# A change to a kernel

A Trainium2 kernel in Tile for eight cores. Each change is traced through the code before it is run; then its result is given, and at the end why.

## The inputs

From the reference program:

~~~python
D_MODEL = 2048
BATCH = 1
SEQ = 512
DEPTH = 1
CONV_GROUPS = 8
CONV_WIDTH = D_MODEL // 2
CONV_K = 3
SGU_GROUPS = 8
SGU_WIDTH = D_MODEL // 2
SGU_GROUP_DIM = SGU_WIDTH // SGU_GROUPS
CHUNK = 128
N_BRANCH = 2
BRANCH_WIDTH = CONV_WIDTH
D_IN = 3 * CONV_WIDTH + 2 * SGU_WIDTH + N_BRANCH * D_MODEL
N_EXPERT_GROUPS = 4
EXPERTS_PER_GROUP = 8
N_EXPERTS = N_EXPERT_GROUPS * EXPERTS_PER_GROUP
TOP_K = 2
D_EXPERT = D_MODEL // 4
MOE_BLOCK = 128
EPS = 1e-6
kernel_name = "hybrid_conv_sgu_hmoe_block"
_drawn_inputs = setup_float32
def setup_float32(seed: int = 0) -> dict:
    key = jax.random.key(0)
    ks = jax.random.split(key, 24)
    def nrm(k, shape, scale):
        return jax.random.normal(k, shape, jnp.float32) * scale
    d = D_MODEL
    return {
        "x": nrm(ks[0], (BATCH, SEQ, d), 1.0),
        "norm1_g": 1.0 + nrm(ks[1], (DEPTH, d), 0.02),
        "w_in": nrm(ks[2], (DEPTH, d, D_IN), d ** -0.5),
        "b_gate": nrm(ks[3], (DEPTH, N_BRANCH * d), 0.02),
        "conv_w": nrm(ks[4], (DEPTH, CONV_K, CONV_WIDTH), CONV_K ** -0.5),
        "ln_v_g": 1.0 + nrm(ks[5], (DEPTH, SGU_WIDTH), 0.02),
        "ln_v_b": nrm(ks[6], (DEPTH, SGU_WIDTH), 0.02),
        "sgu_w": nrm(ks[7], (DEPTH, SGU_GROUPS, CHUNK, CHUNK), CHUNK ** -0.5),
        "sgu_b": 1.0 + nrm(ks[8], (DEPTH, SGU_GROUPS, CHUNK), 0.02),
        "w_branch": nrm(ks[9], (DEPTH, N_BRANCH, BRANCH_WIDTH, d), BRANCH_WIDTH ** -0.5),
        "w_out": nrm(ks[10], (DEPTH, d, d), d ** -0.5),
        "norm2_g": 1.0 + nrm(ks[11], (DEPTH, d), 0.02),
        "router_g": nrm(ks[12], (DEPTH, d, N_EXPERT_GROUPS), d ** -0.5),
        "router_g_b": nrm(ks[13], (DEPTH, N_EXPERT_GROUPS), 0.01),
        "router_e": nrm(ks[14], (DEPTH, d, N_EXPERTS), d ** -0.5),
        "router_e_b": nrm(ks[15], (DEPTH, N_EXPERTS), 0.01),
        "w_gate": nrm(ks[16], (DEPTH, N_EXPERTS, d, D_EXPERT), d ** -0.5),
        "w_up": nrm(ks[17], (DEPTH, N_EXPERTS, d, D_EXPERT), d ** -0.5),
        "w_down": nrm(ks[18], (DEPTH, N_EXPERTS, D_EXPERT, d), D_EXPERT ** -0.5),
        "final_g": 1.0 + nrm(ks[19], (d,), 0.02),
    }
def setup_float32(seed=0):
    import zlib
    import numpy as np
    out = dict(_drawn_inputs(seed))
    spreads = {}
    factors = {'b_gate': 3.573,
     'ln_v_g': 18.981,
     'ln_v_b': 21.524,
     'sgu_b': 14.431,
     'router_g_b': 17.749,
     'router_e_b': 22.021,
     'final_g': 8.479,
     'norm2_g': 4.738}
    for name, (base, spread) in spreads.items():
        noise = np.random.default_rng([zlib.crc32(name.encode()), seed]).standard_normal(out[name].shape)
        drawn = base * np.exp(spread * noise) if base else spread * noise
        out[name] = __import__('jax').numpy.asarray(drawn.astype(out[name].dtype))
    for name, factor in factors.items():
        out[name] = (out[name] * factor).astype(out[name].dtype)
    return out
def setup_inputs():
    return {k: jnp.asarray(v).astype(jnp.bfloat16) for k, v in setup_float32(0).items()}
~~~

## The kernel

This version passes the check below. Parts that the changes do not touch are left out, as marked.

~~~python
import concourse.bass as bass
from concourse import mybir
from concourse.masks import make_identity
F32 = mybir.dt.float32
BF = mybir.dt.bfloat16
F16 = mybir.dt.float16
I32 = mybir.dt.int32
U32 = mybir.dt.uint32
AF = mybir.ActivationFunctionType
OP = mybir.AluOpType
AX = mybir.AxisListType
G = [list(range(8))]
KB = 1024
EPS = 1e-6
SC = 2.0 ** -6
ALL = ("core_a", "core_b", "hbm")
def input_shard_spec():
    return {
        "w_gate": (None, ALL, None, None),
        "w_up": (None, ALL, None, None),
        "w_down": (None, ALL, None, None),
        "w_branch": (None, None, None, ALL),
# ... lines 23 to 29 left out
def kernel(tc, ins, outs):
    nc = tc.nc
    pid = nc.partition_id()
    V, S, T, P = nc.vector, nc.scalar, nc.tensor, nc.gpsimd
    ybuf = nc.dram_tensor("ybuf", [33, 128, 256], BF)
    ZROW = 4096.0
    loads = []
    def load(out, in_, depth=3, eng=None, after=None):
        d = (eng or nc.sync).dma_start(out=out, in_=in_)
        if depth and len(loads) >= depth:
            tc.add_manual_dep(
                d.ins, loads[-depth].ins.name,
                mybir.DependencyInfo(mybir.DependencyClass.Sync, mybir.DependencyReason.DATA),
                reason="bound the loads in flight")
        if after is not None:
            tc.add_manual_dep(
                d.ins, after.ins.name,
                mybir.DependencyInfo(mybir.DependencyClass.Sync, mybir.DependencyReason.DATA),
                reason="leave the queues to the exchange")
        if depth:
            loads.append(d)
        return d
    win = ins["w_in"].rearrange("o (k p) n -> p (o k) n", p=128)
    with tc.sbuf_pool(name="big", bufs=1) as big, tc.sbuf_pool(name="cst", bufs=1) as cst, tc.psum_pool(name="psum", bufs=1) as pp:
        banks = [pp.tile([128, 512], F32, name="bank%d" % i) for i in range(8)]
        turn = {"ps": 0, "pst": 0}
        def ps():
            turn["ps"] += 1
            return banks[turn["ps"] % 6]
        def pst(dt):
            turn["pst"] += 1
            return banks[6 + turn["pst"] % 2][:, 0:256].bitcast(dt)
        def bt(name, shape, dt, off):
            return big.tile(shape, dt, name=name, offset=off)
        x_tok = bt("x_tok", [128, 4, 2048], BF, 0)
        y_all = bt("y_all", [128, 8, 2, 512], F16, 160 * KB)
        xnT = bt("xnT", [128, 16, 512], F16, 96 * KB)
        m_all = bt("m_all", [128, 8, 2, 512], F16, 112 * KB)
        def ct(name, shape, dt):
            return cst.tile(shape, dt, name=name)
        st_all = ct("st_all", [128, 8, 24], F32)
        lg_all = ct("lg_all", [128, 8, 148], F32)
# ... lines 72 to 81 left out
        xmine = bt("xmine", [128, 4, 256], BF, 92 * KB)
# ... lines 83 to 92 left out
        prt = ct("prt", [128, 148], F32)
        make_identity(nc, id32[:])
        V.tensor_copy(out=id16[:], in_=id32[:])
# ... lines 96 to 108 left out
        V.tensor_copy(out=idb[:], in_=id32[:])
# ... lines 110 to 112 left out
        xr = ins["x"].rearrange("o (t p) d -> p (o t) d", p=128)
        Y = nc.sync
# ... lines 115 to 120 left out
        for n in "uc":
            for q in range(2):
                load(wins[n][:, q * 8:(q + 1) * 8, :], win[:, q * 8:(q + 1) * 8, bass.ds(pid * 128 + offs[n], 128)])
        for r in range(2):
            Y.dma_start(out=rows[32 + 2 * r:34 + 2 * r, :],
                        in_=ins["b_gate"][0:1, bass.ds(pid * 256 + 2048 * r, 256)].rearrange("o (k p) -> (o k) p", p=128))
        Y.dma_start(out=rows[36:39, :], in_=ins["conv_w"].rearrange("o k p -> (o k) p"))
        Y.dma_start(out=wst[:], in_=ins["sgu_w"].rearrange("o g t s -> t (o g s)"))
        Y.dma_start(out=sgb[:], in_=ins["sgu_b"].rearrange("o g t -> o (g t)"))
        for n in "ab":
            for q in range(2):
                load(wins[n][:, q * 8:(q + 1) * 8, :], win[:, q * 8:(q + 1) * 8, bass.ds(pid * 128 + offs[n], 128)])
        Y.dma_start(out=lng[:], in_=ins["ln_v_g"].broadcast_to([128, 128]))
        Y.dma_start(out=lnb[:], in_=ins["ln_v_b"].broadcast_to([128, 128]))
        gw = []
        for r in range(2):
            w = bt("wing%d" % r, [128, 16, 256], BF, (64 + 8 * r) * KB)
            for q in range(2):
                load(w[:, q * 8:(q + 1) * 8, :], win[:, q * 8:(q + 1) * 8, bass.ds(pid * 256 + 5120 + 2048 * r, 256)])
            gw.append(w)
        w_br = bt("w_br", [128, 16, 256], BF, 80 * KB)
        for q in range(2):
            load(w_br[:, q * 8:(q + 1) * 8, :], ins["w_branch"][:, q].rearrange("o (k p) n -> p (o k) n", p=128))
        w_out = bt("w_out", [128, 16, 256], BF, 128 * KB)
        for q in range(2):
            load(w_out[:, q * 8:(q + 1) * 8, :], ins["w_out"].rearrange("o (k p) n -> p (o k) n", p=128)[:, q * 8:(q + 1) * 8, :])
        Y.dma_start(out=xmine[:], in_=xr[:, :, bass.ds(pid * 256, 256)])
        Y.dma_start(out=g2bc[:], in_=ins["norm2_g"][0:1, bass.ds(pid * 256, 256)].broadcast_to([128, 256]))
        Y.dma_start(out=rbias[:, 0:4], in_=ins["router_g_b"][0:1, :].broadcast_to([128, 4]))
        Y.dma_start(out=rbias[:, 4:36], in_=ins["router_e_b"][0:1, :].broadcast_to([128, 32]))
        Y.dma_start(out=rt[:, :, 0:4], in_=ins["router_g"][0, bass.ds(pid * 256, 256), :].rearrange("(k p) n -> p k n", p=128))
        Y.dma_start(out=rt[:, :, 4:36], in_=ins["router_e"][0, bass.ds(pid * 256, 256), :].rearrange("(k p) n -> p k n", p=128))
        Y.dma_start(out=fgbc[:], in_=ins["final_g"].rearrange("(o d) -> o d", o=1)[0:1, bass.ds(pid * 256, 256)].broadcast_to([128, 256]))
        if True:
            with tc.sbuf_pool(name="mix", bufs=1) as mx:
                def mt(name, shape, dt, bufs=1):
                    return mx.tile(shape, dt, name=name, tag=name, bufs=bufs)
                with tc.collective(replica_groups=G, shared_outs=[st_all[:], y_all[:], m_all[:]], sems=5) as cc:
                    V.memset(onesel[:], 1.0)
                    P.affine_select(out=onesel[:], in_=onesel[:], pattern=[[1, 8], [0, 128]], compare_op=OP.is_equal, fill=0.0, base=0, channel_multiplier=-1)
                    P.iota(tab[:], pattern=[[128, 32]], base=-1, channel_multiplier=0, allow_small_or_imprecise_dtypes=True)
                    V.memset(tab[:].rearrange("p (r l) -> p r l", l=4)[:, :, 3], 1e6)
                    def small_cols(r0, r1):
                        pt = pst(BF)
                        T.transpose(pt[:, 0:r1 - r0], rows[r0:r1, :], idb[r0:r1, r0:r1])
                        V.tensor_copy(out=cols[:, r0:r1], in_=pt[:, 0:r1 - r0])
# ... lines 167 to 170 left out
                    pv = ps()
                    def vmm(k):
                        T.matmul(pv[:], lhsT=wins["v"][:, k, :], rhs=xnT[:, k, :], start=(k == 0), stop=(k == 15))
                    for k in range(16):
                        p = pst(BF)
                        for t in range(4):
                            T.transpose(p[:, t * 128:(t + 1) * 128], x_tok[:, t, k * 128:(k + 1) * 128], idb[:])
                        V.tensor_scalar(xnT[:, k, :], p[:], cols[:, k:k + 1], None, op0=OP.mult)
                        if k >= 2:
                            vmm(k - 2)
# ... lines 181 to 185 left out
                    vmm(15)
                    def proj(w, c0=0):
                        p = ps()
                        for k in range(16):
                            T.matmul(p[:], lhsT=w[:, k, c0:c0 + 128], rhs=xnT[:, k, :], start=(k == 0), stop=(k == 15))
                        return p
                    V.tensor_reduce(out=ss[:], in_=ssc[:], axis=AX.X, op=OP.add)
                    V.tensor_scalar(ss[:], ss[:], 1.0 / 2048, EPS, op0=OP.mult, op1=OP.add)
                    P.tensor_tensor(out=ss[:], in0=ss[:], in1=nhalf[:], op=OP.pow)
                    diag = bt("diag", [128, 4, 128], F16, 144 * KB)
                    for t in range(4):
                        V.tensor_scalar(diag[:, t, :], id32[:], ss[:, t:t + 1], None, op0=OP.mult)
                    pu = proj(wins["u"])
                    prb = ps()
# ... lines 200 to 205 left out
                    V.tensor_tensor(out=tv[:], in0=pv[:], in1=rbc[:], op=OP.mult)
                    S.activation(out=gv[:], in_=tv[:], func=AF.Gelu_apprx_tanh)
                    gu = mt("gu", [128, 512], F32)
                    V.tensor_tensor(out=gu[:], in0=pu[:], in1=rbc[:], op=OP.mult)
                    S.activation(out=gu[:], in_=gu[:], func=AF.Gelu_apprx_tanh)
                    V.tensor_tensor(out=rbc2[:], in0=rbc[:], in1=rbc[:], op=OP.mult)
                    pc = proj(wins["c"])
                    pvt = pst(F16)
                    for t in range(4):
                        T.transpose(pvt[:, t * 128:(t + 1) * 128], gv[:, t * 128:(t + 1) * 128], id16[:])
                    small_cols(32, 39)
                    vt = mt("vt", [128, 4, 128], F32)
                    V.tensor_copy(out=vt[:].rearrange("p a b -> p (a b)"), in_=pvt)
                    st = mt("st", [128, 4, 6], F32)
                    for t in range(4):
                        V.bn_stats(out=st[:, t, :], in_=vt[:, t, :])
                    cc.remote_dma_broadcast_einops(st_all[:], st[:].rearrange("p a b -> p (a b)"), remote_sem=cc.sems[0], repeat="R p f -> S p R f")
                    cc.wait_inc(cc.sems[0], 16, acquire=[st_all[:]])
                    cpre = bt("cpre", [128, 512], F32, 152 * KB)
                    V.tensor_tensor(out=cpre[:], in0=pc[:], in1=rbc2[:], op=OP.mult)
# ... lines 226 to 229 left out
                    y = mt("y", [128, 2, 512], F16)
                    def send_y(r):
                        cc.remote_dma_broadcast_einops(y_all[:, :, r, :], y[:, r, :], remote_sem=cc.sems[1 + r], repeat="R p f -> S p R f")
                        cc.wait_inc(cc.sems[1 + r], 16, acquire=[y_all[:, :, r, :]])
                    pxa = proj(wins["a"])
                    xc = mt("xc", [128, 514], F32)
# ... lines 236 to 252 left out
                    V.tensor_tensor(out=vt[:], in0=vt[:], in1=lng[:].unsqueeze(1).broadcast_to([128, 4, 128]), op=OP.mult)
                    V.tensor_tensor(out=vh[:], in0=vt[:], in1=lnb[:].unsqueeze(1).broadcast_to([128, 4, 128]), op=OP.add)
                    V.scalar_tensor_tensor(y[:, 0, :], pb[:], SC, cv[:], op0=OP.mult, op1=OP.mult)
                    send_y(0)
                    gs = {}
                    def gate(d, r):
                        pg = proj(gw[r], d * 128)
                        g = bt("g%d%d" % (d, r), [128, 512], F16, (88 + 2 * d + r) * KB)
                        tg = mt("tg", [128, 512], F32, 2)
                        V.tensor_tensor(out=tg[:], in0=pg[:], in1=rbc[:], op=OP.mult)
                        S.activation(out=g[:], in_=tg[:], func=AF.Sigmoid, bias=cols[:, 32 + 2 * r + d:33 + 2 * r + d])
                        gs[d, r] = g
                    gate(0, 0)
                    pm = ps()
                    for t in range(4):
                        T.matmul(pm[:, t * 128:(t + 1) * 128], lhsT=vh[:, t, :], rhs=wsT[:], start=True, stop=False)
                        T.matmul(pm[:, t * 128:(t + 1) * 128], lhsT=ones_r[:], rhs=sgb[:], start=False, stop=True)
                    V.scalar_tensor_tensor(y[:, 1, :], pm[:], SC, gu[:], op0=OP.mult, op1=OP.mult)
                    send_y(1)
                    m = bt("m", [128, 2, 512], F16, 136 * KB)
                    for d in range(2):
                        for g in ([(0, 1), (1, 0)] if d == 0 else [(1, 1)]):
                            gate(*g)
                        tmp = []
                        for r in range(2):
                            pbr = ps()
                            for k in range(8):
                                T.matmul(pbr[:], lhsT=w_br[:, r * 8 + k, d * 128:(d + 1) * 128], rhs=y_all[:, k, r, :], start=(k == 0), stop=(k == 7))
                            tt = bt("br%d" % r, [128, 512], F32, (138 + 2 * r) * KB)
                            V.tensor_tensor(out=tt[:], in0=pbr[:], in1=gs[d, r][:], op=OP.mult)
                            tmp.append(tt)
                        V.tensor_tensor(out=m[:, d, :], in0=tmp[0][:], in1=tmp[1][:], op=OP.add)
                        cc.remote_dma_broadcast_einops(m_all[:, :, d, :], m[:, d, :], remote_sem=cc.sems[3 + d], repeat="R p f -> S p R f")
                        cc.wait_inc(cc.sems[3 + d], 16, acquire=[m_all[:, :, d, :]])
                    m_send = cc.last_trigger
                hTok = bt("hTok", [128, 8, 4, 256], BF, 160 * KB)
                with tc.collective(replica_groups=G, shared_outs=[lg_all[:], hTok[:]], sems=5) as cc:
                    V.tensor_scalar(xmine[:], xmine[:], SC, None, op0=OP.mult)
                    hg = bt("hg", [128, 4, 256], F16, 152 * KB)
                    hb = bt("hb", [128, 4, 256], BF, 154 * KB)
                    hgT = bt("hgT", [128, 2, 512], F16, 156 * KB)
                    jh = bt("jh", [128, 256], BF, 158 * KB)
                    pl = ps()
                    phs = [ps() for t in range(4)]
                    for d in range(2):
                        for t in range(4):
                            for r in range(8):
                                T.matmul(phs[t][:, 0:256], lhsT=m_all[:, r, d, t * 128:(t + 1) * 128], rhs=w_out[:, 2 * r + d, :], start=(d + r == 0), stop=(d + r == 8))
                    for t in range(4):
                        ph = phs[t]
                        V.tensor_tensor(out=h[:, t, :], in0=ph[:, 0:256], in1=xmine[:, t, :], op=OP.add)
                        V.tensor_tensor(out=hg[:, t, :], in0=h[:, t, :], in1=g2bc[:], op=OP.mult)
                        S.activation(out=jh[:], in_=h[:, t, :], func=AF.Square, accum_out=prt[:, 16 + t:17 + t])
                        pt = pst(F16)
                        for d in range(2):
                            T.transpose(pt[:, d * 128:(d + 1) * 128], hg[:, t, d * 128:(d + 1) * 128], id16[:])
                        S.copy(out=hgT[:, :, t * 128:(t + 1) * 128], in_=pt[:, 0:256].rearrange("p (d c) -> p d c", d=2))
                        V.tensor_copy(out=hb[:, t, :], in_=hg[:, t, :])
                        for d in range(2):
                            T.matmul(pl[:, t * 36:(t + 1) * 36], lhsT=hgT[:, d, t * 128:(t + 1) * 128], rhs=rt[:, d, :], start=(d == 0), stop=(d == 1))
                        if t == 3:
                            plv = pl[:, 0:144].rearrange("p (t n) -> p t n", n=36)
                            V.tensor_copy(out=prt[:, 20:148].rearrange("p (t n) -> p t n", n=32), in_=plv[:, :, 4:36])
                            S.copy(out=prt[:, 0:16].rearrange("p (t n) -> p t n", n=4), in_=plv[:, :, 0:4])
                            cc.remote_dma_broadcast_einops(lg_all[:], prt[:], remote_sem=cc.sems[0], repeat="R p f -> S p R f")
                            cc.wait_inc(cc.sems[0], 16, acquire=[lg_all[:]])
                        cc.remote_dma_broadcast_einops(hTok[:, :, t, :], hb[:, t, :], remote_sem=cc.sems[1 + t], repeat="R p f -> S p R f")
                        cc.wait_inc(cc.sems[1 + t], 16, acquire=[hTok[:, :, t, :]])
                    last_send = cc.last_trigger
        order.__exit__(None, None, None)
        wg, wu, wd = [], [], []
        for e in range(4):
            o = 48 * KB * (e % 3)
            a = bt("wg%d" % e, [128, 16, 512], BF, o)
            b = bt("wu%d" % e, [128, 16, 512], BF, o + 16 * KB)
            c = bt("wd%d" % e, [128, 4, 2048], BF, o + 32 * KB)
            for w, n in ((a, "w_gate"), (b, "w_up")):
                src = ins[n][0, e].rearrange("(k p) n -> p k n", p=128)
                for q in range(4):
                    load(w[:, q * 4:(q + 1) * 4, :], src[:, q * 4:(q + 1) * 4, :],
                         after=None if e == 0 else m_send if e == 1 and n == "w_gate" else last_send)
            src = ins["w_down"][0, e].rearrange("(k p) n -> p k n", p=128)
            for q in range(4):
                load(c[:, :, q * 512:(q + 1) * 512], src[:, :, q * 512:(q + 1) * 512], after=last_send if e else None)
            wg.append(a), wu.append(b), wd.append(c)
        fin = bt("fin", [128, 8, 4, 129], F32, 48 * KB)
        y3 = bt("y3", [128, 8, 256], BF, 168 * KB)
        with tc.sbuf_pool(name="moe", bufs=1) as mo:
            def mt(name, shape, dt, bufs=1):
                return mo.tile(shape, dt, name=name, tag=name, bufs=bufs)
            order = tc.manual_schedule(engines={mybir.EngineType.DVE, mybir.EngineType.PE})
            order.__enter__()
            lg = mt("lg", [128, 148], F32)
            lgr = lg_all[:].rearrange("p r f -> p f r")
            V.tensor_reduce(out=lg[:, 0:20], in_=lgr[:, 0:20, :], axis=AX.X, op=OP.add)
            rstd = mt("rstd", [128, 4], F32)
            V.tensor_scalar(rstd[:], lg[:, 16:20], 1.0 / 2048, EPS * SC * SC, op0=OP.mult, op1=OP.add)
            P.tensor_tensor(out=rstd[:], in0=rstd[:], in1=nhalf[:], op=OP.pow)
            V.tensor_reduce(out=lg[:, 20:148], in_=lgr[:, 20:148, :], axis=AX.X, op=OP.add)
            Lg = lg[:, 0:16].rearrange("p (t n) -> p t n", n=4)
            Le = lg[:, 20:148].rearrange("p (t n) -> p t n", n=32)
            V.tensor_tensor(out=Lg, in0=Lg, in1=rstd[:].unsqueeze(2).broadcast_to([128, 4, 4]), op=OP.mult)
            V.tensor_tensor(out=Le, in0=Le, in1=rstd[:].unsqueeze(2).broadcast_to([128, 4, 32]), op=OP.mult)
            V.tensor_tensor(out=Lg, in0=Lg, in1=rbias[:, 0:4].unsqueeze(1).broadcast_to([128, 4, 4]), op=OP.add)
            V.tensor_tensor(out=Le, in0=Le, in1=rbias[:, 4:36].unsqueeze(1).broadcast_to([128, 4, 32]), op=OP.add)
            gm = mt("gm", [128, 4], F32)
            V.tensor_reduce(out=gm[:], in_=Lg, axis=AX.X, op=OP.max)
# ... lines 360 to 379 left out
            M = mt("M", [128, 4, 32], BF)
# ... lines 381 to 393 left out
            r1 = mt("r1", [128, 4, 4], F32)
            V.tensor_tensor(out=r1[:], in0=pk[:, 0:4, bass.ds(pid * 4, 4)], in1=M[:, :, bass.ds(pid * 4, 4)], op=OP.mult)
            sel = mt("sel", [128, 4, 4, 128], BF)
            def build_sel(e):
                for t in range(4):
                    V.tensor_scalar(sel[:, e, t, :], iota128[:], r1[:, t, e:e + 1], rstd[:, t:t + 1], op0=OP.is_equal, op1=OP.mult)
# ... lines 400 to 402 left out
            build_sel(1)
            order.__exit__(None, None, None)
            with tc.collective(replica_groups=G, shared_outs=[ybuf[:]], sems=3) as cc:
                order = tc.manual_schedule(engines={mybir.EngineType.PE})
# ... lines 407 to 409 left out
                pdn = banks[6:8]
                xs, srs = {}, {}
                def select(e):
                    rn = T.value_load(cnti[0:1, e:e + 1], min_val=1, max_val=128)
                    sr = T.shape_register(e)
                    T.move_shape([sr], [[(1, rn)]])
                    srs[e] = sr
                    xs[e] = bt("xsel%d" % e, [128, 16, 128], BF, (144 + 4 * (e % 2)) * KB)
                    for q in range(4):
                        for k4 in range(4):
                            k = q * 4 + k4
                            for t in range(4):
                                T.matmul(psel[q][:, k4, :].shape_from_register(sr), lhsT=hTok[:, k // 2, t, (k % 2) * 128:(k % 2 + 1) * 128],
                                         rhs=sel[:, e, t, :].shape_from_register(sr), start=(t == 0), stop=(t == 3))
                        (V.tensor_copy if q % 2 else S.copy)(out=xs[e][:, q * 4:(q + 1) * 4, :], in_=psel[q])
                hTs = {}
                def gate_up(e):
                    sr = srs[e]
                    for w, p in ((wg, pgu[0]), (wu, pgu[1])):
                        for j in range(4):
                            for k in range(16):
                                T.matmul(p[:, j, :].shape_from_register(sr), lhsT=w[e][:, k, j * 128:(j + 1) * 128],
                                         rhs=xs[e][:, k, :].shape_from_register(sr), start=(k == 0), stop=(k == 15))
                    sg = mt("sg", [128, 4, 128], BF)
                    hTs[e] = mt("hT", [128, 4, 128], BF, 2)
                    S.activation(out=sg[:], in_=pgu[0], func=AF.Silu)
                    V.tensor_tensor(out=hTs[e][:], in0=pgu[1], in1=sg[:], op=OP.mult)
                def down(e):
                    ye = bt("ye%d" % e, [128, 4, 512], BF, (152 if e < 2 else 160) * KB + 4 * KB * (e % 2))
                    for n in range(4):
                        p = pdn[n % 2]
                        for j in range(4):
                            T.matmul(p[:], lhsT=hTs[e][:, j, :], rhs=wd[e][:, j, n * 512:(n + 1) * 512], start=(j == 0), stop=(j == 3))
                        if n % 2:
                            V.tensor_scalar(ye[:, n, :], p[:], ws[:, e:e + 1], None, op0=OP.mult)
                        else:
                            S.activation(out=ye[:, n, :], in_=p[:], func=AF.Copy, scale=ws[:, e:e + 1])
                    src = ye[:].rearrange("p a (b c) -> p (a b) c", c=256)
                    if e < 3:
                        dst = ybuf[0:32].rearrange("(r l) p c -> r l p c", l=4)[:, e]
                        cc.remote_dma_broadcast_einops(dst, src, remote_sem=cc.sems[e], rearrange="R p S c -> S R p c")
                        cc.wait_inc(cc.sems[e], 16, acquire=[dst])
                    else:
                        cc.remote_dma_broadcast_einops(y3[:], src, remote_sem=cc.sems[0], rearrange="R p S c -> S p R c")
                        cc.wait_inc(cc.sems[0], 16, acquire=[y3[:]])
                select(0)
                gwt = mt("gwt", [128, 4], F32)
                w1 = mt("w1", [128, 4], F32)
                w2 = mt("w2", [128, 4], F32)
                S.activation(out=ex[:], in_=ex[:], func=AF.Exp)
                V.tensor_reduce(out=gwt[:], in_=ex[:], axis=AX.X, op=OP.add)
                V.reciprocal(out=gwt[:], in_=gwt[:])
                V.tensor_tensor(out=w2[:], in0=top[:, :, 1], in1=top[:, :, 0], op=OP.subtract)
                S.activation(out=w2[:], in_=w2[:], func=AF.Exp)
                V.tensor_scalar(w1[:], w2[:], 1.0, None, op0=OP.add)
                V.reciprocal(out=w1[:], in_=w1[:])
                V.scalar_tensor_tensor(w1[:], w1[:], SC, gwt[:], op0=OP.mult, op1=OP.mult)
                V.reciprocal(out=gwt[:], in_=rstd[:])
                V.tensor_tensor(out=w1[:], in0=w1[:], in1=gwt[:], op=OP.mult)
                V.tensor_tensor(out=w2[:], in0=w2[:], in1=w1[:], op=OP.mult)
                W = mt("W", [128, 4, 4], F32)
                W2 = mt("W2", [128, 4, 4], F32)
                Wb = mt("Wb", [128, 4, 4], BF)
                own = bass.ds(pid * 4, 4)
                V.tensor_tensor(out=W[:], in0=Mj[0][:, :, own], in1=w1[:].unsqueeze(2).broadcast_to([128, 4, 4]), op=OP.mult)
                V.tensor_tensor(out=W2[:], in0=Mj[1][:, :, own], in1=w2[:].unsqueeze(2).broadcast_to([128, 4, 4]), op=OP.mult)
                V.tensor_tensor(out=Wb[:], in0=W[:], in1=W2[:], op=OP.add)
                for e in (2, 3):
                    build_sel(e)
                select(1)
                gate_up(0)
                pw = banks[6][:, 0:4]
                for e in range(4):
                    for t in range(4):
                        T.matmul(pw[:, e:e + 1], lhsT=sel[:, e, t, :], rhs=Wb[:, t, e:e + 1], start=(t == 0), stop=(t == 3))
                ws = mt("ws", [128, 4], F32)
                V.tensor_copy(out=ws[:], in_=pw)
                down(0)
                select(2)
                gate_up(1)
                down(1)
                select(3)
                rowi = mt("rowi", [128, 4, 2], U32)
                tm = mt("tm", [128, 4, 32], F32)
                ro = mt("ro", [128, 4], F32)
                hi = mt("hi", [128, 4], F32)
                zt = mt("zt", [128, 256], BF)
                P.memset(zt[:], 0.0)
                P.dma_start(out=ybuf[32], in_=zt[:])
                for j in range(2):
                    V.tensor_tensor(out=tm[:], in0=Mj[j][:], in1=rk[:, 0:4, :], op=OP.mult)
                    V.tensor_reduce(out=ro[:], in_=tm[:], axis=AX.X, op=OP.add)
                    V.tensor_scalar(hi[:], ro[:], 128.5, 1e6, op0=OP.is_ge, op1=OP.mult)
                    V.tensor_tensor(out=ro[:], in0=ro[:], in1=hi[:], op=OP.add)
                    V.tensor_tensor(out=tm[:], in0=Mj[j][:], in1=tab[:].unsqueeze(1).broadcast_to([128, 4, 32]), op=OP.mult)
                    V.tensor_reduce(out=hi[:], in_=tm[:], axis=AX.X, op=OP.add)
                    V.tensor_tensor(out=ro[:], in0=ro[:], in1=hi[:], op=OP.add)
                    V.tensor_scalar(rowi[:, :, j], ro[:], ZROW, None, op0=OP.min)
                r3 = mt("r3", [128, 4, 8], F16)
                wave3 = lambda a: a.rearrange("p t (r l) -> p t r l", l=4)[:, :, :, 3]
                V.tensor_tensor(out=r3[:], in0=wave3(rk[:, 0:4, :]), in1=wave3(M[:]), op=OP.mult)
                pr = banks[6][:, 0:256].bitcast(F16)
                for t in range(4):
                    T.transpose(pr[0:8, t * 128:(t + 1) * 128], r3[:, t, :], id16[:])
                rT = mt("rT", [8, 512], F16)
                V.tensor_copy(out=rT[:], in_=pr[0:8, :])
                oneh = bt("oneh", [128, 8, 512], BF, 152 * KB)
                gate_up(2)
                for r in range(8):
                    p = banks[r % 4]
                    T.matmul(p[:], lhsT=onesel[:, r, :], rhs=rT[:], start=True, stop=True)
                    V.tensor_scalar(oneh[:, r, :], p[:], iotap[:, 0:1], None, op0=OP.is_equal)
                down(2)
                order.__exit__(None, None, None)
            with tc.collective(replica_groups=G, shared_outs=[y3[:], fin[:]], sems=5) as cc:
                order = tc.manual_schedule(engines={mybir.EngineType.PE})
                order.__enter__()
                gate_up(3)
                gt = [[bt("gt%d%d" % (t, j), [128, 256], BF, 172 * KB + 512 * (2 * t + j)) for j in range(2)] for t in range(4)]
                yrows = ybuf[:].rearrange("a p f -> (a p) f")
                for t in range(4):
                    for j in range(2):
                        P.indirect_dma_start(out=gt[t][j][:], out_offset=None, in_=yrows,
                                             in_offset=bass.IndirectOffsetOnAxis(ap=rowi[:, t, j:j + 1], axis=0))
                        V.tensor_tensor(out=h[:, t, :], in0=h[:, t, :], in1=gt[t][j][:], op=OP.add)
                down(3)
                fout = bt("fout", [128, 4, 129], F32, 90 * KB)
                jk = mt("jk", [128, 256], BF)
                sq = mt("sq", [128, 4], F32)
                rs = mt("rs", [128, 4], F32)
                o = bt("o", [128, 4, 8, 256], BF, 72 * KB)
                orr = outs[0].rearrange("o (t p) d -> p (o t) d", p=128)
                for t in range(4):
                    p = banks[t]
                    for r in range(8):
                        T.matmul(p[:, 0:256], lhsT=oneh[:, r, t * 128:(t + 1) * 128], rhs=y3[:, r, :], start=(r == 0), stop=(r == 7))
                    V.tensor_tensor(out=h[:, t, :], in0=p[:, 0:256], in1=h[:, t, :], op=OP.add)
                    S.activation(out=jk[:], in_=h[:, t, :], func=AF.Square, accum_out=fout[:, t, 128:129])
                    V.tensor_tensor(out=fout[:, t, 0:128].bitcast(BF), in0=h[:, t, :], in1=fgbc[:], op=OP.mult)
                    cc.remote_dma_broadcast_einops(fin[:, :, t, :], fout[:, t, :], remote_sem=cc.sems[1 + t], repeat="R p f -> S p R f")
                    cc.wait_inc(cc.sems[1 + t], 16, acquire=[fin[:, :, t, :]])
                order.__exit__(None, None, None)
                for t in range(4):
                    V.tensor_reduce(out=sq[:, t:t + 1], in_=fin[:, :, t, 128], axis=AX.X, op=OP.add)
                    V.tensor_scalar(sq[:, t:t + 1], sq[:, t:t + 1], 1.0 / 2048, EPS * SC * SC, op0=OP.mult, op1=OP.add)
                    S.activation(out=sq[:, t:t + 1], in_=sq[:, t:t + 1], func=AF.Sqrt)
                    V.reciprocal(out=rs[:, t:t + 1], in_=sq[:, t:t + 1])
                    V.tensor_scalar(o[:, t], fin[:, :, t, 0:128].bitcast(BF), rs[:, t:t + 1], None, op0=OP.mult)
                    nc.sync.dma_start(out=orr[:, t, :], in_=o[:, t].rearrange("p r c -> p (r c)"))
~~~

## The check

Each version is built for the chip and then run in the instruction-level simulator with its race detector on. The run must end, and the outputs must be finite and agree with the reference within bounds. A version can fail by a data race, a semaphore race, a deadlock, NaN or inf, wrong values, a read of memory that it has not written, or a refusal by the build. The simulator fills memory that was never written with NaN and refuses most reads of bytes that still belong to an earlier tile. Tile gives a tile its slot at its first write; tiles of one tag take their slots in the order in which the code first writes them, while other ready work may be reordered; a deadlock over slots is found when the kernel is built.

## Change 1, to the kernel above

~~~diff
--- before.py
+++ after.py
@@ -144,7 +144,6 @@
         w_out = bt("w_out", [128, 16, 256], BF, 128 * KB)
         for q in range(2):
             load(w_out[:, q * 8:(q + 1) * 8, :], ins["w_out"].rearrange("o (k p) n -> p (o k) n", p=128)[:, q * 8:(q + 1) * 8, :])
-        Y.dma_start(out=xmine[:], in_=xr[:, :, bass.ds(pid * 256, 256)])
         Y.dma_start(out=g2bc[:], in_=ins["norm2_g"][0:1, bass.ds(pid * 256, 256)].broadcast_to([128, 256]))
         Y.dma_start(out=rbias[:, 0:4], in_=ins["router_g_b"][0:1, :].broadcast_to([128, 4]))
         Y.dma_start(out=rbias[:, 4:36], in_=ins["router_e_b"][0:1, :].broadcast_to([128, 32]))
@@ -155,7 +154,7 @@
             with tc.sbuf_pool(name="mix", bufs=1) as mx:
                 def mt(name, shape, dt, bufs=1):
                     return mx.tile(shape, dt, name=name, tag=name, bufs=bufs)
-                with tc.collective(replica_groups=G, shared_outs=[st_all[:], y_all[:], m_all[:]], sems=5) as cc:
+                with tc.collective(replica_groups=G, shared_outs=[st_all[:], y_all[:], m_all[:]], sems=6) as cc:
                     V.memset(onesel[:], 1.0)
                     P.affine_select(out=onesel[:], in_=onesel[:], pattern=[[1, 8], [0, 128]], compare_op=OP.is_equal, fill=0.0, base=0, channel_multiplier=-1)
                     P.iota(tab[:], pattern=[[128, 32]], base=-1, channel_multiplier=0, allow_small_or_imprecise_dtypes=True)
@@ -209,6 +208,7 @@
                     V.tensor_tensor(out=gu[:], in0=pu[:], in1=rbc[:], op=OP.mult)
                     S.activation(out=gu[:], in_=gu[:], func=AF.Gelu_apprx_tanh)
                     V.tensor_tensor(out=rbc2[:], in0=rbc[:], in1=rbc[:], op=OP.mult)
+                    V.tensor_scalar(xmine[:], x_tok[:, :, bass.ds(pid * 256, 256)], SC, None, op0=OP.mult)
                     pc = proj(wins["c"])
                     pvt = pst(F16)
                     for t in range(4):
@@ -270,54 +270,75 @@
                     V.scalar_tensor_tensor(y[:, 1, :], pm[:], SC, gu[:], op0=OP.mult, op1=OP.mult)
                     send_y(1)
                     m = bt("m", [128, 2, 512], F16, 136 * KB)
-                    for d in range(2):
-                        for g in ([(0, 1), (1, 0)] if d == 0 else [(1, 1)]):
-                            gate(*g)
+                    def branch(d, c0, c1, sem):
                         tmp = []
                         for r in range(2):
                             pbr = ps()
                             for k in range(8):
-                                T.matmul(pbr[:], lhsT=w_br[:, r * 8 + k, d * 128:(d + 1) * 128], rhs=y_all[:, k, r, :], start=(k == 0), stop=(k == 7))
-                            tt = bt("br%d" % r, [128, 512], F32, (138 + 2 * r) * KB)
-                            V.tensor_tensor(out=tt[:], in0=pbr[:], in1=gs[d, r][:], op=OP.mult)
+                                T.matmul(pbr[:, 0:c1 - c0], lhsT=w_br[:, r * 8 + k, d * 128:(d + 1) * 128], rhs=y_all[:, k, r, c0:c1], start=(k == 0), stop=(k == 7))
+                            tt = bt("br%d%d" % (r, c1 - c0), [128, c1 - c0], F32, (138 + 2 * r) * KB)
+                            V.tensor_tensor(out=tt[:], in0=pbr[:, 0:c1 - c0], in1=gs[d, r][:, c0:c1], op=OP.mult)
                             tmp.append(tt)
-                        V.tensor_tensor(out=m[:, d, :], in0=tmp[0][:], in1=tmp[1][:], op=OP.add)
-                        cc.remote_dma_broadcast_einops(m_all[:, :, d, :], m[:, d, :], remote_sem=cc.sems[3 + d], repeat="R p f -> S p R f")
-                        cc.wait_inc(cc.sems[3 + d], 16, acquire=[m_all[:, :, d, :]])
+                        V.tensor_tensor(out=m[:, d, c0:c1], in0=tmp[0][:], in1=tmp[1][:], op=OP.add)
+                        cc.remote_dma_broadcast_einops(m_all[:, :, d, c0:c1], m[:, d, c0:c1], remote_sem=sem, repeat="R p f -> S p R f")
+                        cc.wait_inc(sem, 16, acquire=[m_all[:, :, d, c0:c1]])
+                    gate(0, 1)
+                    gate(1, 0)
+                    branch(0, 0, 512, cc.sems[3])
+                    gate(1, 1)
+                    branch(1, 0, 256, cc.sems[4])
+                    branch(1, 256, 512, cc.sems[5])
                     m_send = cc.last_trigger
                 hTok = bt("hTok", [128, 8, 4, 256], BF, 160 * KB)
-                with tc.collective(replica_groups=G, shared_outs=[lg_all[:], hTok[:]], sems=5) as cc:
-                    V.tensor_scalar(xmine[:], xmine[:], SC, None, op0=OP.mult)
+                with tc.collective(replica_groups=G, shared_outs=[lg_all[:], hTok[:]], sems=3) as cc:
                     hg = bt("hg", [128, 4, 256], F16, 152 * KB)
                     hb = bt("hb", [128, 4, 256], BF, 154 * KB)
                     hgT = bt("hgT", [128, 2, 512], F16, 156 * KB)
                     jh = bt("jh", [128, 256], BF, 158 * KB)
                     pl = ps()
                     phs = [ps() for t in range(4)]
-                    for d in range(2):
-                        for t in range(4):
-                            for r in range(8):
-                                T.matmul(phs[t][:, 0:256], lhsT=m_all[:, r, d, t * 128:(t + 1) * 128], rhs=w_out[:, 2 * r + d, :], start=(d + r == 0), stop=(d + r == 8))
-                    for t in range(4):
-                        ph = phs[t]
-                        V.tensor_tensor(out=h[:, t, :], in0=ph[:, 0:256], in1=xmine[:, t, :], op=OP.add)
+                    def hmm(d, t):
+                        for r in range(8):
+                            T.matmul(phs[t][:, 0:256], lhsT=m_all[:, r, d, t * 128:(t + 1) * 128], rhs=w_out[:, 2 * r + d, :], start=(d + r == 0), stop=(d + r == 8))
+                    def residual(t):
+                        V.tensor_tensor(out=h[:, t, :], in0=phs[t][:, 0:256], in1=xmine[:, t, :], op=OP.add)
                         V.tensor_tensor(out=hg[:, t, :], in0=h[:, t, :], in1=g2bc[:], op=OP.mult)
                         S.activation(out=jh[:], in_=h[:, t, :], func=AF.Square, accum_out=prt[:, 16 + t:17 + t])
+                    def flip(t):
                         pt = pst(F16)
                         for d in range(2):
                             T.transpose(pt[:, d * 128:(d + 1) * 128], hg[:, t, d * 128:(d + 1) * 128], id16[:])
                         S.copy(out=hgT[:, :, t * 128:(t + 1) * 128], in_=pt[:, 0:256].rearrange("p (d c) -> p d c", d=2))
-                        V.tensor_copy(out=hb[:, t, :], in_=hg[:, t, :])
+                    def logits(t):
                         for d in range(2):
                             T.matmul(pl[:, t * 36:(t + 1) * 36], lhsT=hgT[:, d, t * 128:(t + 1) * 128], rhs=rt[:, d, :], start=(d == 0), stop=(d == 1))
-                        if t == 3:
-                            plv = pl[:, 0:144].rearrange("p (t n) -> p t n", n=36)
-                            V.tensor_copy(out=prt[:, 20:148].rearrange("p (t n) -> p t n", n=32), in_=plv[:, :, 4:36])
-                            S.copy(out=prt[:, 0:16].rearrange("p (t n) -> p t n", n=4), in_=plv[:, :, 0:4])
-                            cc.remote_dma_broadcast_einops(lg_all[:], prt[:], remote_sem=cc.sems[0], repeat="R p f -> S p R f")
-                            cc.wait_inc(cc.sems[0], 16, acquire=[lg_all[:]])
-                        cc.remote_dma_broadcast_einops(hTok[:, :, t, :], hb[:, t, :], remote_sem=cc.sems[1 + t], repeat="R p f -> S p R f")
-                        cc.wait_inc(cc.sems[1 + t], 16, acquire=[hTok[:, :, t, :]])
+                    for t in range(4):
+                        hmm(0, t)
+                    hmm(1, 0)
+                    residual(0)
+                    hmm(1, 1)
+                    residual(1)
+                    flip(0)
+                    hmm(1, 2)
+                    residual(2)
+                    flip(1)
+                    logits(0)
+                    hmm(1, 3)
+                    residual(3)
+                    flip(2)
+                    logits(1)
+                    flip(3)
+                    logits(2)
+                    logits(3)
+                    plv = pl[:, 0:144].rearrange("p (t n) -> p t n", n=36)
+                    V.tensor_copy(out=prt[:, 20:148].rearrange("p (t n) -> p t n", n=32), in_=plv[:, :, 4:36])
+                    S.copy(out=prt[:, 0:16].rearrange("p (t n) -> p t n", n=4), in_=plv[:, :, 0:4])
+                    cc.remote_dma_broadcast_einops(lg_all[:], prt[:], remote_sem=cc.sems[0], repeat="R p f -> S p R f")
+                    cc.wait_inc(cc.sems[0], 16, acquire=[lg_all[:]])
+                    for t in range(0, 4, 2):
+                        V.tensor_copy(out=hb[:, t:t + 2, :], in_=hg[:, t:t + 2, :])
+                        cc.remote_dma_broadcast_einops(hTok[:, :, t:t + 2, :], hb[:, t:t + 2, :], remote_sem=cc.sems[1 + t // 2], repeat="R p t f -> S p R t f")
+                        cc.wait_inc(cc.sems[1 + t // 2], 16, acquire=[hTok[:, :, t:t + 2, :]])
                     last_send = cc.last_trigger
         order.__exit__(None, None, None)
         wg, wu, wd = [], [], []
@@ -328,15 +349,15 @@
             c = bt("wd%d" % e, [128, 4, 2048], BF, o + 32 * KB)
             for w, n in ((a, "w_gate"), (b, "w_up")):
                 src = ins[n][0, e].rearrange("(k p) n -> p k n", p=128)
-                for q in range(4):
-                    load(w[:, q * 4:(q + 1) * 4, :], src[:, q * 4:(q + 1) * 4, :],
+                for q in range(8):
+                    load(w[:, q * 2:(q + 1) * 2, :], src[:, q * 2:(q + 1) * 2, :], depth=4,
                          after=None if e == 0 else m_send if e == 1 and n == "w_gate" else last_send)
             src = ins["w_down"][0, e].rearrange("(k p) n -> p k n", p=128)
             for q in range(4):
                 load(c[:, :, q * 512:(q + 1) * 512], src[:, :, q * 512:(q + 1) * 512], after=last_send if e else None)
             wg.append(a), wu.append(b), wd.append(c)
         fin = bt("fin", [128, 8, 4, 129], F32, 48 * KB)
-        y3 = bt("y3", [128, 8, 256], BF, 168 * KB)
+        y3 = bt("y3", [128, 8, 256], BF, 65 * KB)
         with tc.sbuf_pool(name="moe", bufs=1) as mo:
             def mt(name, shape, dt, bufs=1):
                 return mo.tile(shape, dt, name=name, tag=name, bufs=bufs)
@@ -414,7 +435,7 @@
                     sr = T.shape_register(e)
                     T.move_shape([sr], [[(1, rn)]])
                     srs[e] = sr
-                    xs[e] = bt("xsel%d" % e, [128, 16, 128], BF, (144 + 4 * (e % 2)) * KB)
+                    xs[e] = bt("xsel%d" % e, [128, 16, 128], BF, (144 + 4 * e) * KB)
                     for q in range(4):
                         for k4 in range(4):
                             k = q * 4 + k4
@@ -435,7 +456,7 @@
                     S.activation(out=sg[:], in_=pgu[0], func=AF.Silu)
                     V.tensor_tensor(out=hTs[e][:], in0=pgu[1], in1=sg[:], op=OP.mult)
                 def down(e):
-                    ye = bt("ye%d" % e, [128, 4, 512], BF, (152 if e < 2 else 160) * KB + 4 * KB * (e % 2))
+                    ye = bt("ye%d" % e, [128, 4, 512], BF, (160 + 4 * (e % 2)) * KB)
                     for n in range(4):
                         p = pdn[n % 2]
                         for j in range(4):
@@ -486,8 +507,6 @@
                 V.tensor_copy(out=ws[:], in_=pw)
                 down(0)
                 select(2)
-                gate_up(1)
-                down(1)
                 select(3)
                 rowi = mt("rowi", [128, 4, 2], U32)
                 tm = mt("tm", [128, 4, 32], F32)
@@ -513,19 +532,21 @@
                     T.transpose(pr[0:8, t * 128:(t + 1) * 128], r3[:, t, :], id16[:])
                 rT = mt("rT", [8, 512], F16)
                 V.tensor_copy(out=rT[:], in_=pr[0:8, :])
-                oneh = bt("oneh", [128, 8, 512], BF, 152 * KB)
-                gate_up(2)
+                oneh = bt("oneh", [128, 8, 512], BF, 168 * KB)
                 for r in range(8):
                     p = banks[r % 4]
                     T.matmul(p[:], lhsT=onesel[:, r, :], rhs=rT[:], start=True, stop=True)
                     V.tensor_scalar(oneh[:, r, :], p[:], iotap[:, 0:1], None, op0=OP.is_equal)
+                gate_up(1)
+                down(1)
+                gate_up(2)
                 down(2)
                 order.__exit__(None, None, None)
             with tc.collective(replica_groups=G, shared_outs=[y3[:], fin[:]], sems=5) as cc:
                 order = tc.manual_schedule(engines={mybir.EngineType.PE})
                 order.__enter__()
                 gate_up(3)
-                gt = [[bt("gt%d%d" % (t, j), [128, 256], BF, 172 * KB + 512 * (2 * t + j)) for j in range(2)] for t in range(4)]
+                gt = [[bt("gt%d%d" % (t, j), [128, 256], BF, 88 * KB + 512 * (2 * t + j)) for j in range(2)] for t in range(4)]
                 yrows = ybuf[:].rearrange("a p f -> (a p) f")
                 for t in range(4):
                     for j in range(2):
@@ -533,7 +554,7 @@
                                              in_offset=bass.IndirectOffsetOnAxis(ap=rowi[:, t, j:j + 1], axis=0))
                         V.tensor_tensor(out=h[:, t, :], in0=h[:, t, :], in1=gt[t][j][:], op=OP.add)
                 down(3)
-                fout = bt("fout", [128, 4, 129], F32, 90 * KB)
+                fout = bt("fout", [128, 4, 129], F32, 92 * KB)
                 jk = mt("jk", [128, 256], BF)
                 sq = mt("sq", [128, 4], F32)
                 rs = mt("rs", [128, 4], F32)
~~~

### Trace

1. The hunks, in order.
 - The DMA into `xmine` is removed. `sems` goes from 5 to 6 in the first collective.
 - A `V.tensor_scalar` now writes `xmine` from `x_tok[:, :, bass.ds(pid * 256, 256)]` times SC, and the in-place scaling is dropped.
 - The branch loop becomes `branch(d, c0, c1, sem)`. d=1 runs in two halves on sems[4] and sems[5], with tiles `br0512`, `br1512`, `br0256`, `br1256`.
 - The second collective has 3 semaphores. Its work is split into `hmm`, `residual`, `flip` and `logits`, and hTok goes out in two pairs of t.
 - Gate/up loads become eight pieces with depth 4. `y3` moves to 65 KB.
 - `xsel` goes to 144+4e KB, `ye` to 160+4(e%2) KB, `oneh` to 168 KB, `gt` to 88 KB, `fout` to 92 KB.
 - `gate_up(1)` and `down(1)` move behind `select(3)` and the one-hot build; `gate_up(2)` moves behind them.

2. `xmine`. Are the bytes right? `x_tok` is [128,4,2048] and is transposed raw by t and k, with normalisation applied later through `ss`. The slice gives [128,4,256], the shape of `xmine`. SC is 2^-6, a power of two, so bf16 stays exact on normal values. Both operands are in SBUF, and a pid-based slice on VectorE also appears in `M[:, :, bass.ds(pid * 4, 4)]`. The loading of `x_tok` is in left-out lines, but the printed transposes already read all its columns. `wg0` at 0–16 KB replaces `x_tok` only after its readers. The removed scaling has its replacement, so SC is applied once.

3. `branch`. d=0 has 512 columns; d=1 takes 0:256 and then 256:512. `br0512` spans 138–140 KB and `br0256` 138–139 KB; `br1512` starts at 140 KB. The later tile waits for the earlier one's readers, which are the DVE add just before in program order. The gates are written before use: (0,0) and (0,1) before d=0, (1,0) and (1,1) before d=1. The semaphores are 3, 4 and 5, each with one broadcast and one wait for 16; six exist. Each half acquires exactly the columns it receives, so together `m_all` is covered.

4. `hmm`. Could accumulation be lost by the interleaving? `pl` and four `phs` are five successive turns of a six-bank ring, hence five distinct banks. In `phs[t]` the start is at d=0, r=0 and the stop at d=1, r=7 (1+7=8). No other start falls in that bank between. The Trainium skill's PSUM page says a start clears the written bits of its whole bank in the quadrants written; the four groups in `pl` run one after another, each complete before the next start. This closes.

5. `flip` and `logits`. `flip(0)` and `flip(2)` share one of banks 6 and 7, and `flip(2)` waits for the ScalarE copy of `flip(0)`. `logits(t)` always follows `flip(t)`. PE never waits on something behind it here: apart from its bank, `flip(t)` needs only `residual(t)`, whose matmuls are ahead.

6. hTok sends. t=0 uses sems[1] and t=2 uses sems[2], and the logits use sems[0]; three exist. Source [128,2,256] and destination [128,8,2,256] match the pattern `R p t f -> S p R t f`. `hb[:, t:t + 2, :]` is copied just before each send.

7. Loads. Eight pieces of two k rows cover 16. `loads[-4]` exists by then and always names an earlier load, so the added edges point backwards.

8. Late tiles. `fin` is 8·4·129·4 = 16512 bytes from 48 KB and ends at 65664; `y3` starts at 65·1024 = 66560 and ends at 69 KB. `o` spans 72–88 KB, `gt` 88–92 KB, `fout` 92 KB plus 2064 bytes. They lie over the e=1 weights, whose last readers, `gate_up(1)` and `down(1)`, precede the last collective. No overlap among themselves.

9. `xsel`. Each is 4 KB: 144, 148, 152, 156, ending at 160 KB. The earlier `hg`, `hb`, `hgT`, `jh` at 152–158.5 KB have had their last readers in the second collective. This closes.

10. `ye`. Each is 4·512·2 = 4 KB. `ye0` and `ye2` sit at 160–164 KB, `ye1` and `ye3` at 164–168 KB. The line `hTok = bt("hTok", [128, 8, 4, 256], BF, 160 * KB)` is unchanged: 16384 bytes, 160–176 KB. One rank's part is 2 KB, so `ye0` lies on ranks 0 and 1, which every `select` reads at k=0..3 through `hTok[:, k // 2, t, ...]`. Is hTok dead when `ye0` is first written?

11. The order on PE, inside `manual_schedule(engines={mybir.EngineType.PE})`, is `select(0)`, `select(1)`, `gate_up(0)`, the `pw` matmuls, `down(0)`, `select(2)`, `select(3)`. So hTok still has two rounds of readers after `down(0)`. Before the change, `ye0` and `ye1` were at 152 and 156 KB, off hTok, and `ye2` at 160 KB came after `select(3)`. That spacing is gone for `ye0`.

12. Does that merely delay, or does it close a cycle? Running `down(0)` by hand:
 - n=0: four matmuls into `pdn[0]`, bank 6, then `S.activation(out=ye[:, 0, :], ...)`, the first write of `ye0`. It needs 160–164 KB, held by hTok until its last reader, in `select(3)`.
 - n=1: matmuls into bank 7, then the VectorE write of `ye[:, 1, :]`, under the same need.
 - n=2: matmuls into bank 6 again, which must wait until the n=0 evacuation has read it.
 
 PE stands at n=2. `select(2)` and `select(3)` are behind it in the fixed order. The evacuation waits for `select(3)`, `select(3)` for PE to pass n=2, and n=2 for the evacuation. The cycle is closed.

13. Could anything free it? Only PE is pinned, but all the readers of hTok after this point are PE matmuls, so moving ScalarE or VectorE work does not help. Two banks cannot hold four output pieces. Could `ye0` instead take the bytes early, making a later hTok read stale? A tile takes its slot at first write, and the slot is free only after all accessors of the earlier tile, so the wait comes first.

14. The rest, briefly. `oneh` at 168–176 KB also lies on hTok, but its writes come after `select(3)`. `ye1` is written in `down(1)`, now after `select(3)`. `ye2` follows the send of `ye0`. These would be sound; only `ye0` is early.

15. Weighing: the residual, branch, logits and load changes hold. The one fault is the placement of `ye0` on a live hTok with `down(0)` ahead of `select(2)` and `select(3)` on a pinned PE. It does not depend on timing. The forecast is a deadlock over the slot, expected when the kernel is scheduled at build; a stale-tile read is a distant second.

Verdict before the run: it deadlocks (chance of passing: 4 in 100).

### Result

The version deadlocked.

~~~text
concourse.bass_interp.DeadlockException: Deadlock detected!
Tile ye0_1262 (needed by I-1267, InstActivation from kernel.py::467) is waiting for a slot of tag 'offset=163840 bytes=4096 bufs=1 align_bytes=32' of pool 'big' (bufs=1); live tiles on the bytes of that tag's free slots: hTok_634.
Tile wd3_820 (needed by I-837, InstDMACopy from kernel.py::38) is waiting for a slot of tag 'offset=32768 bytes=16384 bufs=1 align_bytes=32' of pool 'big' (bufs=1); all of that tag's slots are held by wd0_751.
If the tiles on a line above must be live at the same time, raise bufs= for their tag or give some of them another tag.
If tiles on the same bytes must be live at the same time, give one of them other bytes, for example with offset= or a larger ring window.
Core 0, ins I-840, InstDMACopy from kernel.py::38 deadlocked waiting for instruction I-837, InstDMACopy from kernel.py::38 to complete in instruction I-840
Core 0, ins I-1273, InstMatmult from kernel.py::463 deadlocked waiting for instruction I-1267, InstActivation from kernel.py::467 to complete in instruction I-1273
Core 0, ins I-1274, InstMatmult from kernel.py::463 deadlocked waiting for instruction I-1273, InstMatmult from kernel.py::463 to start in instruction I-1274
Core 0, ins I-1275, InstMatmult from kernel.py::463 deadlocked waiting for instruction I-1274, InstMatmult from kernel.py::463 to start in instruction I-1275
Core 0, ins I-1277, InstActivation from kernel.py::467 deadlocked waiting for instruction I-1276, InstMatmult from kernel.py::463 to complete in instruction I-1277
Core 0, ins I-1278, InstMatmult from kernel.py::463 deadlocked waiting for instruction I-1272, InstTensorScalarPtr from kernel.py::465 to complete in instruction I-1278
Core 0, ins I-1280, InstMatmult from kernel.py::463 deadlocked waiting for instruction I-1279, InstMatmult 
~~~

## Trying a fix

Steps 10 to 12 found it. The message's `ye0_1262`, needed by I-1267, waits at offset 163840, 160 KB, for live `hTok_634`; I-1273, a matmul, waits for I-1267. The `wd3_820` line only follows, since `down(0)` still holds `wd0_751`. `ye0` needs bytes already dead after `gate_up(0)`.

~~~diff
--- before.py
+++ after.py
@@ -457,5 +457,5 @@
                     V.tensor_tensor(out=hTs[e][:], in0=pgu[1], in1=sg[:], op=OP.mult)
                 def down(e):
-                    ye = bt("ye%d" % e, [128, 4, 512], BF, (160 + 4 * (e % 2)) * KB)
+                    ye = bt("ye%d" % e, [128, 4, 512], BF, (144 + 4 * e) * KB)
                     for n in range(4):
                         p = pdn[n % 2]
~~~

Each `ye` takes exactly the 4 KB of its own `xsel`, whose last reader is `gate_up(e)`, ahead of `down(e)` on the pinned PE in all four rounds. The four tiles end at 160 KB, so they touch neither `hTok` nor `oneh`, and no `xsel` still to be read is covered. What remains is a second fault that the deadlock hid, perhaps in the moved `xmine` or the late tiles; the recount shows none. Chance of passing: 88 in 100.

The patched version passed the check.

The run confirms that with `ye` at `(144 + 4 * e) * KB` the slots are granted and the outputs agree; no chip ran it. The patch cures the fault for the check and keeps the order of rounds that the change set. It adds no wait beyond the one `hTs[e]` already brings, since `down(e)` needs `gate_up(e)` anyway. Moving `ye0` alone to 144 KB would also break the circle, but that was not run.

## Why change 1 failed

By the check's rule a tile takes its slot at its first write, and waits until the last use of the tile on its bytes. With PE pinned, that last use must not stand behind a matmul that waits for this first write. Before the change `down(0)` stood just as early, but `ye0` lay at 152 KB, outside `hTok`, and `ye2` at 160 KB came only after `select(3)`.

On a chip. The build stops while the instructions are being ordered, so no program exists and nothing reaches a chip.

The trace in hindsight. The forecast was right. Steps 10 to 12 decided it: `ye0` over a live `hTok`, two selects still to come, and bank 6 needed again at n=2. Step 11 took the fixed PE order from the `manual_schedule` line, while the lines just after it are left out; the message's chain of matmuls bears it out. Step 13's question whether the bytes could be taken early is settled: the tile waited for its slot. Step 14 found that `oneh` also lies on `hTok` but is written after `select(3)`; that stands in the patched version too, with the same order protecting it. The trace did not foresee the knock-on wait of `wd3` for `wd0`.

To carry over. When a change moves a tile onto the bytes of another, list every later use of the old tile in the pinned engine order, and check that none stands behind an instruction that needs the new tile's first write to finish, for instance through a reused PSUM bank.
